# A change to a kernel

A Trainium2 kernel in Tile for eight cores. Each change is traced through the code before it is run; then its result is given, and at the end why.

## The inputs

From the reference program:

~~~python
D_MODEL = 1024
BATCH = 1
SEQ = 256
DEPTH = 1
DEC_BATCH = 1
DEC_SEQ = 1024
PAST_LEN = 128
GLA_HEADS = 4
GLA_DK = 64
GLA_DV = 128
GLA_QK_WIDTH = GLA_HEADS * GLA_DK
GLA_WIDTH = GLA_HEADS * GLA_DV
GLA_GATE_RANK = 16
GLA_GATE_TAU = 16.0
GLA_CHUNK = 64
RWKV_HEAD = 64
RWKV_WIDTH = D_MODEL - GLA_WIDTH
RWKV_HEADS = RWKV_WIDTH // RWKV_HEAD
RWKV_DECAY_RANK = 64
RWKV_AAA_RANK = 64
RWKV_GATE_RANK = 128
RWKV_GN_EPS = 64e-5
MIX_WIDTH = GLA_WIDTH + RWKV_WIDTH
GLA_SPLITS = (GLA_QK_WIDTH, GLA_QK_WIDTH, GLA_WIDTH, GLA_WIDTH, GLA_GATE_RANK, GLA_GATE_RANK)
RWKV_SPLITS = (RWKV_WIDTH, RWKV_WIDTH, RWKV_WIDTH, RWKV_DECAY_RANK, RWKV_DECAY_RANK, RWKV_AAA_RANK, RWKV_GATE_RANK)
GLA_COLS = sum(GLA_SPLITS)
RWKV_COLS = sum(RWKV_SPLITS)
IN_COLS = GLA_COLS + RWKV_COLS
D_FF = 2816
MEM_TOKENS = 256
MEM_HEADS = 4
MEM_HEAD_DIM = D_MODEL // MEM_HEADS
LN_EPS = 1e-5
DEEPNORM_ALPHA = (2.0 * DEPTH) ** 0.25
DEEPNORM_BETA = (8.0 * DEPTH) ** -0.25
~~~

The reference program's inputs, by name, type and shape, before any split over the cores:

~~~text
x_prompt: bfloat16 [1, 256, 1024]
x_sample: bfloat16 [1, 1024, 1024]
mem_prompt: bfloat16 [1, 256, 1024]
mem_sample: bfloat16 [1, 256, 1024]
ffn1_w_in: bfloat16 [1, 1024, 5632]
ffn1_w_out: bfloat16 [1, 2816, 1024]
ln_ffn1_g: bfloat16 [1, 1024]
ln_ffn1_b: bfloat16 [1, 1024]
mix_w_in: bfloat16 [1, 1024, 3424]
gla_gate_up_fwd: bfloat16 [1, 16, 256]
gla_gate_b_fwd: bfloat16 [1, 256]
gla_gate_up_bwd: bfloat16 [1, 16, 256]
gla_gate_b_bwd: bfloat16 [1, 256]
gla_norm_g: bfloat16 [1, 512]
rwkv_mu_prev: bfloat16 [1, 1856]
rwkv_mu_next: bfloat16 [1, 1856]
rwkv_w0_fwd: bfloat16 [1, 512]
rwkv_w_up_fwd: bfloat16 [1, 64, 512]
rwkv_w0_bwd: bfloat16 [1, 512]
rwkv_w_up_bwd: bfloat16 [1, 64, 512]
rwkv_a0: bfloat16 [1, 512]
rwkv_a_up: bfloat16 [1, 64, 512]
rwkv_g_up: bfloat16 [1, 128, 512]
rwkv_k_k: bfloat16 [1, 512]
rwkv_k_a: bfloat16 [1, 512]
rwkv_r_k: bfloat16 [1, 8, 64]
rwkv_lnx_g: bfloat16 [1, 512]
rwkv_lnx_b: bfloat16 [1, 512]
mix_w_out: bfloat16 [1, 1024, 1024]
ln_mix_g: bfloat16 [1, 1024]
ln_mix_b: bfloat16 [1, 1024]
mem_ln_g: bfloat16 [1, 1024]
mem_ln_b: bfloat16 [1, 1024]
ca_w_q: bfloat16 [1, 1024, 1024]
ca_w_kv: bfloat16 [1, 1024, 2048]
ca_w_o: bfloat16 [1, 1024, 1024]
ln_ca_g: bfloat16 [1, 1024]
ln_ca_b: bfloat16 [1, 1024]
ffn2_w_in: bfloat16 [1, 1024, 5632]
ffn2_w_out: bfloat16 [1, 2816, 1024]
ln_ffn2_g: bfloat16 [1, 1024]
ln_ffn2_b: bfloat16 [1, 1024]
~~~

## The kernel

This version passes the check below. Parts that the changes do not touch are left out, as marked.

~~~python
import math
import numpy as np
import ml_dtypes
from concourse import mybir
import concourse.bass as bass
from concourse.replica_groups import get_cc_xor_peer_info
ACT = mybir.ActivationFunctionType
ALU = mybir.AluOpType
BF = mybir.dt.bfloat16
F32 = mybir.dt.float32
HF = mybir.dt.float16
U16 = mybir.dt.uint16
P = 128
GROUPS = [list(range(8))]
ALPHA = 2.0 ** 0.25
NT = 164
NFF = 22
DECAY_SCALE = -math.exp(-0.5)
def input_shard_spec():
    return {}
def _consts():
    cols, parts, off = {}, [], 0
    def add(name, a):
        nonlocal off
        full = np.zeros((P, a.shape[1]), np.float32)
        full[: a.shape[0]] = a
        cols[name] = (off, a.shape[1])
        parts.append(full)
        off += a.shape[1]
# ... lines 30 to 62 left out
def kernel(tc, ins, outs):
    nc = tc.nc
    V, S, T, G = nc.vector, nc.scalar, nc.tensor, nc.gpsimd
# ... lines 66 to 76 left out
    with es:
# ... lines 78 to 80 left out
        def ps(shape, dt=F32, tag="ps", bufs=8):
            return psp.tile(shape, dt, name="ps_" + tag, tag=tag, bufs=bufs)
        def sb(shape, dt, name, tag=None, bufs=1):
            return pool.tile(shape, dt, name=name, tag=tag or name, bufs=bufs)
        def wtile(shape, name):
            return wpool.tile(shape, BF, name=name, tag="w", bufs=5)
        pin = [False]
        def mm(out, lhsT, rhs, start=True, stop=True, **kw):
            i_ = T.matmul(out, lhsT, rhs, start=start, stop=stop, **kw)
            if pin[0]:
                tc.keep_in_program_order(i_)
        def table(name):
            tc.keep_in_program_order(S.preload_act_table_set(name))
        zrhs = sb([P, 512], BF, "zrhs")
        V.memset(zrhs[:], 0.0)
        def warm(n, rhs=None):
            pw = ps([P, 512])
            for _ in range(n):
                tc.keep_in_program_order(T.matmul(pw[:], zrhs[:, 0:P] if rhs is None else rhs, zrhs[:], start=True, stop=True))
        X, XP = ins["x_sample"][0], ins["x_prompt"][0]
# ... lines 101 to 114 left out
        def C(name):
            o, n = ccols[name]
            return ct[:, o : o + n]
        edge = sb([P, 2], F32, "edge")
        nc.scalar.dma_start(out=edge[:], in_=mdram[bass.ds(pida, 1), :, :].rearrange("o p c -> (o p) c"))
        def ffn_in_load(w, c, wt=None):
            if wt is None:
                wt = wtile([P, 8, 2, 256], "win")
            for h in range(2):
                nc.sync.dma_start(
                    out=wt[:, :, h, :],
                    in_=w[:, h * 2816 + c * 256 : h * 2816 + (c + 1) * 256].rearrange("(k p) f -> p k f", p=P),
                )
            return wt
# ... lines 129 to 137 left out
        def vec(which, name, n=None):
            t = (va, vb)[which]
            ap = ins[name][tuple(slice(None) for _ in ins[name].shape)].flatten()
            n = n or ap.shape[0]
            k = n // P
            r0 = row[which]
            (S, G)[which].dma_start(out=t[r0 : r0 + k, :], in_=ap[0 : k * P].rearrange("(r c) -> r c", c=P))
            pcol[name] = (which, r0)
            row[which] += k
# ... lines 147 to 161 left out
        def pv(name, k=0, n=1, rows=slice(0, P)):
            which, r0 = pcol[name]
            return (pva, pvb)[which][rows, r0 + k : r0 + k + n]
# ... lines 165 to 255 left out
            def scale(c):
                sl = slice(2 * c, 2 * c + 2)
                order(V.tensor_tensor(tt[:, sl, 0:n], tt[:, sl, 0:n], rstd[:, 0:n].unsqueeze(1).broadcast_to([P, 2, n]), ALU.mult))
            def affine(k):
                if k in ((1, 3) if pre is None else (1,)):
                    order(G.tensor_scalar(out(k), tt[:, k, 0:n], pv(g, k), pv(b, k), ALU.mult, ALU.add))
                elif k in ((2, 5, 7) if pre is None else (3, 5, 7)):
                    order(S.activation(out(k), tt[:, k, 0:n], ACT.Identity, scale=pv(g, k), bias=pv(b, k)))
                else:
                    order(V.tensor_scalar(out(k), tt[:, k, 0:n], pv(g, k), pv(b, k), ALU.mult, ALU.add))
# ... lines 266 to 278 left out
        def mem_load():
            nc.sync.dma_start(out=ct[:, P : 7 * P], in_=cdram[:, P : 7 * P])
            for s4 in range(4):
                src = (ins["mem_prompt"], ins["mem_sample"])[s4 // 2][0]
                nc.sync.dma_start(out=memt[s4][:], in_=src[(s4 % 2) * P : (s4 % 2 + 1) * P, :])
            for hh in range(2):
                nc.sync.dma_start(
                    out=wkv[:, :, hh * P : (hh + 1) * P],
                    in_=ins["ca_w_kv"][0][:, bass.ds(hh * 1024 + pid * P, P)].rearrange("(k p) f -> p k f", p=P),
                )
        def params():
            for t, o in ((va, pva), (vb, pvb)):
                pt = ps([P, P], BF)
                T.transpose(pt[:], t[:], ident)
                V.tensor_copy(o[:], pt[:])
        def mu_diag():
            mp0, mn0 = pcol["rwkv_mu_prev"][1], pcol["rwkv_mu_next"][1]
            cmu = sb([P, 15], F32, "cmu")
            V.tensor_tensor(cmu[:], pvb[:, mp0 : mp0 + 15], pvb[:, mn0 : mn0 + 15], ALU.add)
            V.tensor_scalar(cmu[:], cmu[:], -1.0, 1.0, ALU.mult, ALU.add)
            for j, (t, o) in enumerate(((pvb, mp0), (cmu, 0), (pvb, mn0))):
                dg = mud[j]
                for i in range(15):
                    if j == 1:
                        S.mul(dg[:, i, :], identH[:], t[:, o + i : o + i + 1])
                    else:
                        G.tensor_scalar(dg[:, i, :], identH[:], t[:, o + i : o + i + 1], None, ALU.mult)
        mag = sb([P, 4, 2], F32, "memag")
        def mem_stats(s4):
            st = sb([P, 2, 6], F32, "memst", bufs=2)
            for hh in range(2):
                V.bn_stats(st[:, hh, :], memt[s4][:, hh * 512 : (hh + 1) * 512])
            V.bn_aggr(mag[:, s4, :], st[:])
        def mem_rstd():
            V.tensor_scalar(mag[:, :, 1], mag[:, :, 1], 1e-5, None, ALU.add)
            S.activation(mag[:, :, 1], mag[:, :, 1], ACT.Ln)
            S.activation(mag[:, :, 1], mag[:, :, 1], ACT.Exp, scale=-0.5)
        def mem_trans(s4):
            mn = sb([P, 1024], HF, "memn", tag=("WU", "bk")[s4 % 2])
            V.tensor_scalar(mn[:], memt[s4][:], mag[:, s4, 0:1], mag[:, s4, 1:2], ALU.subtract, ALU.mult)
            pt = ps([P, 8, P], HF)
            for k in range(8):
                T.transpose(pt[:, k, :], mn[:, k * P : (k + 1) * P], identH[:])
            for k in range(8):
                o = mT[:, k, s4 * P : (s4 + 1) * P]
                if k % 2:
                    S.activation(o, pt[:, k, :], ACT.Identity, scale=pv("mem_ln_g", k), bias=pv("mem_ln_b", k))
                else:
                    V.tensor_scalar(o, pt[:, k, :], pv("mem_ln_g", k), pv("mem_ln_b", k), ALU.mult, ALU.add)
        def mem_k():
            pk = ps([P, 512])
            for k in range(8):
                tc.keep_in_program_order(T.matmul(pk[:], wkv[:, k, 0:P], mT[:, k, :], start=k == 0, stop=k == 7))
            S.copy(kvmine[:, 0:512], pk[:])
        def mem_v():
            pk = ps([P, 4, P])
            for t4 in range(4):
                for k in range(8):
                    tc.keep_in_program_order(T.matmul(pk[:, t4, :], mT[:, k, t4 * P : (t4 + 1) * P], wkv[:, k, P : 2 * P], start=k == 0, stop=k == 7))
            return lambda: S.copy(kvmine[:, 512:1024], pk[:].rearrange("p a b -> p (a b)"))
# ... lines 339 to 396 left out
        def fill():
            evacs.append(mem_v())
        def add_partner(c):
            cs = slice(2 * c, 2 * c + 2)
            V.scalar_tensor_tensor(z1[:, cs, :], zrecv[:, cs, :], 0.5 / ALPHA, z1[:, cs, :], ALU.mult, ALU.add)
# ... lines 402 to 406 left out
        def broadcast(dst, src, sems_name, **kw):
            with tc.collective(replica_groups=GROUPS, shared_outs=[dst], sems=1) as cc:
                (recv,) = cc.sems
                inc = cc.remote_dma_broadcast_einops(dst, src, remote_sem=recv, **kw)
                cc.wait_inc(recv, inc, acquire=[dst])
        mw = ins["mix_w_in"][0]
        def wload(src, c0, n, hold=None):
            wt = wtile([P, 8, 512], "wmix")
            if hold is not None:
                V.tensor_copy(wt[0:1, 0, 0:1], hold)
            nc.sync.dma_start(out=wt[:, :, 0:n], in_=src[:, c0 : c0 + n].rearrange("(k p) f -> p k f", p=P))
            return wt
        wup = sb([P, 2, 512], BF, "wup")
        G.memset(wup[:], 0.0)
        G.dma_start(out=wup[0:64, 0, :], in_=ins["rwkv_w_up_fwd"][0])
        G.dma_start(out=wup[64:128, 1, :], in_=ins["rwkv_w_up_bwd"][0])
        w0 = sb([P, 2, 512], BF, "w0")
        G.memset(w0[:], 0.0)
        G.dma_start(out=w0[0:1, 0, :], in_=ins["rwkv_w0_fwd"][:, :])
        G.dma_start(out=w0[0:1, 1, :], in_=ins["rwkv_w0_bwd"][:, :])
        gup = sb([32, 2, 256], BF, "gup")
        G.memset(gup[:], 0.0)
        G.dma_start(out=gup[0:16, 0, :], in_=ins["gla_gate_up_fwd"][0])
        G.dma_start(out=gup[16:32, 1, :], in_=ins["gla_gate_up_bwd"][0])
        gb0 = sb([32, 2, 256], BF, "gb0")
        G.memset(gb0[:], 0.0)
        G.dma_start(out=gb0[0:1, 0, :], in_=ins["gla_gate_b_fwd"][:, :])
        G.dma_start(out=gb0[0:1, 1, :], in_=ins["gla_gate_b_bwd"][:, :])
        aup = sb([64, 512], BF, "aup")
        G.dma_start(out=aup[:], in_=ins["rwkv_a_up"][0])
        gateup = sb([P, 512], BF, "gateup")
        G.dma_start(out=gateup[:], in_=ins["rwkv_g_up"][0])
        def proj(pp, wt, c0, m):
            for k in range(8):
                mm(pp, wt[:, k, c0 : c0 + m], x1T[:, k, :], k == 0, k == 7)
        pending = []
        def flush(keep=0):
            while len(pending) > keep:
                pending.pop(0)()
# ... lines 446 to 451 left out
            def rest():
                pq = ps([m, n, 162])
                for j in range(n):
                    for o in range(3):
                        mm(pq[:, j, :], mud[o][0:m, idx + j, 0:m], psb[0:m, j, o : o + 162], o == 0, o == 2)
                V.tensor_copy(out, pq[:, :, 0:128])
                V.tensor_copy(out_p, pq[:, :, 130:162])
                if then is not None:
                    then()
            flush()
            pending.append(rest)
        def shift1(wt, c0, idx, m, t, then=None):
            shift(wt, c0, idx, m, 1, t[:, 0:128].unsqueeze(1), t[:, 128:160].unsqueeze(1), then)
# ... lines 465 to 498 left out
        def fill(n=1):
            for _ in range(n):
                if fill_q:
                    fill_q.pop(0)()
# ... lines 503 to 505 left out
            def half_(i):
                if not wt:
                    wt.append(wload(mw, c0, 512, hold))
                pp = ps([P, 2, NT])
                for j in range(2):
                    proj(pp[:, j, :], wt[0], (i + j) * P, P)
                S.mul(o[:, i : i + 2, 0:128], pp[:, :, 1:129], scales[i // 2])
                S.mul(o[:, i : i + 2, 128:160], pp[:, :, 131:163], scales[i // 2])
# ... lines 514 to 516 left out
        def rw_block(c0, idx0, name, mid=None):
            o = sb([P, 4, 160], HF, name)
            wt = wload(mw, 1568 + c0, 512)
            for i in (0, 2):
                if i and mid is not None:
                    mid()
                shift(wt, i * P, idx0 + i, P, 2, o[:, i : i + 2, 0:128], o[:, i : i + 2, 128:160])
            return o
# ... lines 525 to 528 left out
        def gates(src_, n, out_):
            pp = ps([n, 2, 256])
            for d in range(2):
                mm(pp[:, d, :], src_, gup[:, d, :], True, False)
                mm(pp[:, d, :], C("row0")[0:32, 0:n], gb0[:, d, :], False, True)
            ab = sb([P, 2, 256], F32, "la_ab", bufs=2)
            S.activation(ab[0:n], pp[:], ACT.Abs)
            S.activation(ab[0:n], ab[0:n], ACT.Exp, scale=-1.0)
            S.activation(ab[0:n], ab[0:n], ACT.Ln, bias=1.0)
            V.scalar_tensor_tensor(out_[0:n], pp[:], 0.0, ab[0:n], ALU.min, ALU.subtract)
# ... lines 539 to 546 left out
        def kk_1():
            for i in range(4):
                V.tensor_scalar(kkT[:, i, :], krT[:, i, :], pv("rwkv_k_k", i), None, ALU.mult)
            V.tensor_tensor(kq[:], kkT[:], kkT[:], ALU.mult)
            for i in range(4):
                ka1 = sb([P, 1], F32, "ka1", bufs=4)
                V.tensor_scalar(ka1[:], pv("rwkv_k_a", i), -1.0, 1.0, ALU.mult, ALU.add)
                V.tensor_scalar(k2T[:, i, :], aT[:, i, :], pv("rwkv_k_a", i), ka1[:], ALU.mult, ALU.add)
            V.tensor_tensor(k2T[:], k2T[:], krT[:], ALU.mult)
            V.tensor_scalar(nbT[:], aT[:], -1.0, None, ALU.mult)
        def kk_2():
            for i in range(0, 4, 2):
                pp = ps([P, 2, 160])
                mm(pp[:], C("blk64"), kq[:, i : i + 2, :])
                sl = slice(i, i + 2)
                V.tensor_scalar(rn[:, sl, :], pp[:], 1e-24, None, ALU.max)
                S.activation(rn[:, sl, :], rn[:, sl, :], ACT.Ln, scale=2.0 ** 30)
                S.activation(rn[:, sl, :], rn[:, sl, :], ACT.Exp, scale=-0.5, bias=lnb[:])
            for i in range(0, 4, 2):
                sl = slice(i, i + 2)
                V.tensor_tensor(kkT[:, sl, :], kkT[:, sl, :], rn[:, sl, :], ALU.mult)
                V.tensor_tensor(nbT[:, sl, :], nbT[:, sl, :], kkT[:, sl, :], ALU.mult)
# ... lines 569 to 572 left out
        kvall = sb([P, 8, 1024], HF, "kvall", tag="hT")
        broadcast(kvall[:], kvmine[:], "kv", repeat="R p f -> S p R f")
        ar = sb([P, 2, 4, 2, 160], BF, "ar")
        bt = sb([P, 2, 4, 160], BF, "bt")
        kt = sb([P, 2, 4, 160], BF, "kt")
        rho = sb([P, 2, 4, 2], BF, "rho")
        for d in range(2):
            for i in range(4):
# ... lines 581 to 586 left out
                E = sb([P, 322], BF, "E", bufs=4)
# ... lines 588 to 599 left out
        TT = sb([P, 20, P], HF, "TT")
        G.tensor_copy(Tm[:], ident.unsqueeze(1).broadcast_to([P, 20, P]))
        G.tensor_copy(TT[:], ident.unsqueeze(1).broadcast_to([P, 20, P]))
        def lvmask(l, d, n):
            return C(f"lv{l}_{d}").bitcast(U16).unsqueeze(1).broadcast_to([P, n, P])
        def half(ap, l, par):
            return ap.rearrange("p u (b q m) -> p u b q m", q=2, m=1 << l)[:, :, :, par, :]
        def lvh(l, d, par, n):
            v = C(f"lv{l}_{d}").bitcast(U16).rearrange("p (b q m) -> p b q m", q=2, m=1 << l)[:, :, par, :]
            return v.unsqueeze(1).broadcast_to([P, n, 64 >> l, 1 << l])
        def evac_ab(us, n, d, pp):
            V.tensor_tensor(sc[:, us, 0, :], pp, C(f"smask{d}")[:, 0:P].unsqueeze(1).broadcast_to([P, n, P]), ALU.mult)
            V.copy_predicated(half(TT[:, us, :], 0, 1 - d), lvh(0, 1 - d, 1 - d, n), half(pp, 0, 1 - d))
        def special(pp, hp, d, lhs, which):
            hs = slice(hp * 64, hp * 64 + 64)
            for i in range(4):
                qs = slice(i * 32, i * 32 + 32)
                mm(pp[qs, qs], lhs[hs, d, i, 128:160], ar[hs, d, i, which, 128:160], False, True, skip_group_check=True, tile_position=(hp * 64, i * 32))
# ... lines 618 to 623 left out
        def tok_i(i):
            pt = ps([P, 2, 3, P], BF)
            for d in range(2):
                T.transpose(pt[:, d, 0, :], ar[:, d, i, 0, 0:128], ident)
                T.transpose(pt[:, d, 1, :], bt[:, d, i, 0:128], ident)
                T.transpose(pt[:, d, 2, :], kt[:, d, i, 0:128], ident)
            for d in range(2):
                us = slice(d * 8 + 2 * i, d * 8 + 2 * i + 2)
                S.copy(Bt[:, us, 0:64], pt[:, d, 0, :].rearrange("p (a b) -> p a b", a=2))
                S.copy(bk[:, :, us, :], pt[:, d, 1:3, :].rearrange("p q (a b) -> p q a b", a=2))
        def tok_v():
            pt = ps([P, 4, P], HF)
            for i in range(4):
                T.transpose(pt[:, i, :], vT[:, i, 0:128], identH)
            S.copy(vtok[:].rearrange("p a b -> p (a b)"), pt[:].rearrange("p a b -> p (a b)"))
# ... lines 639 to 654 left out
        def vunit(u):
            return vtok[:, u % 8, :] if u < 16 else vpu[:, u % 2, :]
# ... lines 657 to 667 left out
        def px0(parts):
            for u0, n, d in parts:
                px = ps([P, n, 64])
                for u in range(u0, u0 + n):
                    mm(px[:, u - u0, :], sc[:, u, 0, :], half(Tm[:, u : u + 1, :], 0, d)[:, 0])
                V.copy_predicated(half(Tm[:, u0 : u0 + n, :], 0, d), lvh(0, d, d, n), px[:].rearrange("p u (b m) -> p u b m", m=1))
# ... lines 674 to 712 left out
        def rhs_v(g0):
            n = min(8, 20 - g0)
            pp = ps([P, 8, 64])
            for u in range(g0, g0 + n):
                mm(pp[:, u - g0, :], sc[:, u, 1, :], vunit(u))
            S.copy(Bt[:, g0 : g0 + n, 64:128], pp[:, 0:n, :])
# ... lines 719 to 721 left out
        def gla_E(d, i):
# ... lines 723 to 727 left out
            E = sb([P, 162], BF, "Eg", bufs=2)
# ... lines 729 to 736 left out
        def gla_A(hp):
            hs = slice(hp * 64, hp * 64 + 64)
            pp = ps([P, 2, 2, P])
            for d in range(2):
                for i in range(2):
                    mm(pp[:, d, i, :], ktg[hs, d, i, 0:128], qt[hs, d, i, 0:128])
            raw = sb([P, 512], F32, "scr", tag="la_ab", bufs=2)
            S.copy(raw[:], pp[:].rearrange("p a b c -> p (a b c)"))
            rv = raw[:].rearrange("p (a b c) -> p a b c", a=2, b=2)
            for d in range(2):
                G.tensor_tensor(ga[:, hp, d, :, :], rv[:, d], C(f"smask{d}")[:, 256:512].rearrange("p (a b) -> p a b", a=2), ALU.mult)
        def gla_Ap(hp):
            hs = slice(hp * 64, hp * 64 + 64)
            pp = ps([64, 2, 64])
            mm(pp[:].rearrange("p a b -> p (a b)"), C("zeros")[hs, 0:64], C("zeros")[hs, 0:128], True, True)
            for d in range(2):
                for i in range(2):
                    qs = slice(i * 32, i * 32 + 32)
                    mm(pp[qs, d, qs], ktg[hs, d, i, 128:160], qt[hs, d, i, 128:160], False, True, skip_group_check=True, tile_position=(hp * 64, i * 32))
            raw = sb([64, 2, 64], F32, "scrp", bufs=2)
            S.copy(raw[:], pp[:])
            for d in range(2):
                G.tensor_tensor(gap_[:, hp, d, :], raw[:, d, :], C(f"gpm{d}")[0:64, :], ALU.mult)
# ... lines 760 to 778 left out
        def gla_v():
            pth = ps([P, 4, P], HF)
            for i in range(4):
                T.transpose(pth[:, i, :], vgT[:, i, 0:128], identH[:])
            S.copy(vgt[:], pth[:])
            pth = ps([64, 2, P], HF)
            for i in range(2):
                qs = slice(i * 32, i * 32 + 32)
                for hp in range(2):
                    T.transpose(pth[qs, hp, :], vgT[:, 2 * i + hp, 128:160], identH[:])
            S.copy(vgp[:], pth[:])
# ... lines 790 to 792 left out
        def bonus_0():
            tc.keep_in_program_order(G.tensor_tensor(kq[:], rT[:], k2T[:], ALU.mult))
            for i in range(4):
                G.tensor_scalar(bon[:, i, :], kq[:, i, :], pv("rwkv_r_k", i), None, ALU.mult)
        def bonus(i):
            pp = ps([P, 2, 160])
            mm(pp[:], C("blk64"), bon[:, i : i + 2, :])
            S.copy(bonv[:, i : i + 2, :], pp[:])
            G.tensor_tensor(bonv[:, i : i + 2, :], bonv[:, i : i + 2, :], vT[:, i : i + 2, :], ALU.mult)
        def gate_i(i):
            pp = ps([P, 2, 160])
            for j in range(2):
                mm(pp[:, j, :], gateup[:, (i + j) * P : (i + j + 1) * P], gdT[:])
            S.mul(gateT[:, i : i + 2, :], pp[:], 1.0 / ALPHA)
        FS = 388
        send1 = wpool.tile([P, 8, FS], BF, name="send1", tag="w", bufs=5)
# ... lines 809 to 812 left out
        def o_local():
            po = ps([P, 4, P])
            pop = ps([P, 4, 32])
            for h in range(4):
                i, hp = h // 2, h % 2
                for d in range(2):
                    mm(po[:, h, :], vgt[:, h, :], ga[:, hp, d, i, :], d == 0 and h == 0, True, **kw)
            for hp in range(2):
                for d in range(2):
                    mm(pop[:].rearrange("p (i q) t -> p q i t", q=2)[:, hp], vgp[:, hp, :], gap_[:, hp, d, :].rearrange("p (a b) -> p a b", a=2), hp == 0 and d == 0, True, **kw)
            S.copy(oT[:, :, 0:128], po[:])
            S.copy(oT[:, :, 128:160], pop[:])
        gs = sb([P, 4, 160], F32, "gs", tag="rn")
        def silu_g(i):
            sl = slice(i, i + 2)
            G.tensor_scalar(gs[:, sl, :], ggn[:, sl, :], -80.0, None, ALU.max)
            S.activation(gs[:, sl, :], gs[:, sl, :], ACT.Exp, scale=-1.0)
            S.activation(gs[:, sl, :], gs[:, sl, :], ACT.Ln, bias=1.0)
            S.activation(gs[:, sl, :], gs[:, sl, :], ACT.Exp, scale=-1.0)
            for j in range(i, i + 2):
                V.scalar_tensor_tensor(ggn[:, j, :], ggn[:, j, :], pv("gla_norm_g", j), gs[:, j, :], ALU.mult, ALU.mult)
        def pay_rho():
            pr = ps([P, 8, 2])
            for d in range(2):
                for h in range(8):
                    mm(pr[d * 64 : d * 64 + 64, h, :], ident[:, (h % 2) * 64 : (h % 2) * 64 + 64], rho[:, d, h // 2, :])
            S.copy(send1[:, :, 128:258:129], pr[:])
        def pay_gla(sq_):
            pg_ = ps([P, 4, P])
            for d in range(2):
                ds_ = slice(d * 64, d * 64 + 64)
                for h in range(4):
                    i, hp = h // 2, h % 2
                    if sq_ == 0:
                        mm(pg_[ds_, h, :], kgt[:, d, h, :], vgt[:, h, :])
                    else:
                        mm(pg_[ds_, h, :], kgb[:, d, hp, i, :], vgp[:, hp, :])
            S.copy(sgl[:, :, sq_, 258:386], pg_[:])
        def pay_rhog():
            pr = ps([P, 4, 2])
            for d in range(2):
                for h in range(4):
                    mm(pr[d * 64 : d * 64 + 64, h, :], ident[:, (h % 2) * 64 : (h % 2) * 64 + 64], rhog[:, d, h // 2, :])
            S.copy(sgl[:, :, :, 386], pr[:])
        from functools import partial
        fill_q.append(lambda: gates(ggT[:, 0:128], 128, laS))
        fill_q.append(lambda: gates(ggT[:, 128:160], 32, laP))
        ggn = plain_block(1024, "ggn", (1.0, 1.0))
        gg_q = [fill_q.pop(), fill_q.pop()][::-1]
        def rest2(j):
            rest_scores((2 * j, 2 * j + 1))
        bonus_0()
        late = [partial(bonus, 0), partial(gate_i, 0), partial(bonus, 2), partial(gate_i, 2), o_local]
        others = [[gg_q[0]], [gg_q[1]], [partial(tok_i, 2)], [partial(tok_i, 3)],
                  [partial(gla_A, 0), gla_v], [partial(gla_A, 1), gla_k], [tok_v], [tok_p, partial(silu_g, 0)],
                  [partial(gla_Ap, 0), partial(gla_Ap, 1)], [pay_rho, pay_rhog], [partial(silu_g, 2), partial(pay_gla, 0)]]
        others = others[:8] + [others[8] + others[9], others[10]]
        for j in range(10):
            fill_q.append(partial(rest2, j))
            if j == 2:
                fill_q.extend(partial(gla_E, d_, i_) for d_ in range(2) for i_ in range(2))
            fill_q.extend(others[j])
        fill_q.insert(-2, partial(rhs_v, 0))
        fill_q.insert(-2, partial(rhs_v, 8))
        fill_q.append(partial(rhs_v, 16))
        slots = [35]
        def fill_slot():
            n = -(-len(fill_q) // max(1, slots[0]))
            slots[0] -= 1
            fill(n)
            if slots[0] % 2 == 1 and 4 < slots[0] < 29:
                warm(1)
        Xb = sb([P, 20, P], HF, "Xb")
        G.memset(Xb[:], 0.0)
        tgroups = [[(0, 8, 0)], [(8, 8, 1)], [(16, 2, 0), (18, 2, 1)]]
        for l in range(7):
            act = [g_ for g_ in tgroups if not (g_[0][0] >= 16 and l >= 5)]
            def tview(t):
                return t[:].rearrange("p u (b m) -> p u b m", m=1 << l)
            for gi_, parts in enumerate(act):
                if l == 0 and gi_ == 0:
                    fill_slot()
                    continue
                nn = sum(p_[1] for p_ in parts)
                u00 = parts[0][0]
                px = ps([P, nn, 64])
                for u0, n, d in parts:
                    for u in range(u0, u0 + n):
                        mm(px[:, u - u00, :], sc[:, u, 0, :], half(Tm[:, u : u + 1, :], l, d)[:, 0])
                for u0, n, d in parts:
                    if l == 0:
                        V.copy_predicated(half(Tm[:, u0 : u0 + n, :], l, d), lvh(l, d, d, n), tview(px)[:, u0 - u00 : u0 - u00 + n])
                    else:
                        S.copy(half(Xb[:, u0 : u0 + n, :], l, d), tview(px)[:, u0 - u00 : u0 - u00 + n])
                fill_slot()
            if l == 0:
                continue
            for parts in act:
                last = l == 6 or (parts[0][0] >= 16 and l == 4)
                nn = sum(p_[1] for p_ in parts)
                u00 = parts[0][0]
                if not last:
                    pa = ps([P, nn, 64])
                    for u0, n, d in parts:
                        for u in range(u0, u0 + n):
                            mm(pa[:, u - u00, :], TT[:, u, :], half(Xb[:, u : u + 1, :], l, d)[:, 0])
                    for u0, n, d in parts:
                        V.copy_predicated(half(Tm[:, u0 : u0 + n, :], l, d), lvh(l, d, d, n), tview(pa)[:, u0 - u00 : u0 - u00 + n])
                pb = ps([P, nn, 64])
                for u0, n, d in parts:
                    for u in range(u0, u0 + n):
                        mm(pb[:, u - u00, :], Xb[:, u, :], half(TT[:, u : u + 1, :], l, 1 - d)[:, 0])
                for u0, n, d in parts:
                    V.copy_predicated(half(TT[:, u0 : u0 + n, :], l, 1 - d), lvh(l, 1 - d, 1 - d, n), tview(pb)[:, u0 - u00 : u0 - u00 + n])
                fill_slot()
        fill(99)
        groups = [(0, 4, 0), (4, 4, 0), (8, 4, 1), (12, 4, 1), (16, 2, 0), (18, 2, 1)]
        WU = sb([P, 20, P], BF, "WU")
        for u0, n, d in groups:
            pp = ps([P, n, P])
            for u in range(u0, u0 + n):
                mm(pp[:, u - u0, :], TT[:, u, :], Bt[:, u, :])
            (S.copy if u0 % 8 == 0 else V.tensor_copy)(WU[:, u0 : u0 + n, :], pp[:])
            if u0 == 4:
                pay_gla(1)
        recv1 = sb([P, 8, FS], BF, "recv1", tag="TT")
        rid = sb([P, 8, 64], BF, "rid", tag="aT")
        for hp in range(2):
            G.tensor_copy(rid[hp * 64 : hp * 64 + 64, :, :], ident[hp * 64 : hp * 64 + 64, hp * 64 : hp * 64 + 64].unsqueeze(1).broadcast_to([64, 8, 64]))
        for sq_ in range(2):
            pm_ = ps([P, 8, 64])
            mm(pm_[:].rearrange("p a b -> p (a b)"), ident, rid[:].rearrange("p a b -> p (a b)"), True, True)
            pg_ = ps([P, 8, 64])
            for h in range(8):
                i, hp = h // 2, h % 2
                us = [d * 8 + h if sq_ == 0 else 16 + d * 2 + hp for d in range(2)]
                btk, ktk = ([bk[:, q, us[d], :] if sq_ == 0 else bkbd[:, q, d * 2 + hp, i, :] for d in range(2)] for q in range(2))
                for d in range(2):
                    mm(pm_[d * 64 : d * 64 + 64, h, :], WU[:, us[d], 0:64], btk[d], False, True, skip_group_check=True)
                for d in range(2):
                    mm(pg_[d * 64 : d * 64 + 64, h, :], btk[d], WU[:, us[d], 64:128], True, False)
                for d in range(2):
                    mm(pg_[d * 64 : d * 64 + 64, h, :], ktk[d], vunit(us[d]), False, True)
            S.copy(send1[:, :, sq_ * 129 : sq_ * 129 + 64], pm_[:])
            V.tensor_copy(send1[:, :, sq_ * 129 + 64 : sq_ * 129 + 128], pg_[:])
        broadcast(recv1[:], send1[:], "a2a1", rearrange="R p S f -> S p R f")
        QT = sb([P, 8, 160], BF, "QT", tag="Bt")
        for h0 in (0, 4):
            pp = ps([P, 4, P])
            for d in range(2):
                ds_ = slice(d * 64, d * 64 + 64)
                for h in range(h0, h0 + 4):
                    i, hp = h // 2, h % 2
                    u = d * 8 + h
                    mm(pp[ds_, h - h0, :], WU[:, u, 0:64], sc[:, u, 2, :], True, False)
                    mm(pp[ds_, h - h0, :], ident[:, hp * 64 : hp * 64 + 64], ar[:, d, i, 1, 0:128], False, True)
            S.copy(QT[:, h0 : h0 + 4, 0:128], pp[:])
        pp = ps([P, 2, 4, 32])
        for d in range(2):
            ds_ = slice(d * 64, d * 64 + 64)
            for hp in range(2):
                u = 16 + d * 2 + hp
                mm(pp[ds_, hp, :, :], WU[:, u, 0:64], sc[:, u, 2, :].rearrange("p (a b) -> p a b", a=4), True, False)
                mm(pp[ds_, hp, :, :], ident[:, hp * 64 : hp * 64 + 64], ar[:, d, :, 1, 128:160], False, True)
        S.copy(QT[:, :, 128:160].rearrange("p (i q) t -> p q i t", q=2), pp[:])
        qsh = sb([P, 4, 160], BF, "qsh")
        for i in range(2):
            pp = ps([P, 2, 160])
            for d in range(2):
                for hp in range(2):
                    mm(pp[d * 64 : d * 64 + 64, hp, :], ident[:, hp * 64 : hp * 64 + 64], qt[:, d, i, :])
            S.copy(qsh[:, 2 * i : 2 * i + 2, :], pp[:])
        yT = sb([P, 4, 160], HF, "yT", tag="krT")
        py = ps([P, 4, P])
        pyp = ps([P, 4, 32])
        def halves_mm(fn):
            for hp in range(2):
                fn(hp, slice(hp * 64, hp * 64 + 64))
        for i in range(4):
            for d in range(2):
                u = d * 8 + 2 * i
                halves_mm(lambda hp, os_: mm(py[os_, i, :], WU[:, u + hp, 64:128], sc[:, u + hp, 2, :], d == 0 and i == 0, True, **kw))
                halves_mm(lambda hp, os_: mm(py[os_, i, :], vtok[:, 2 * i + hp, :], sc[:, u + hp, 3, :], False, True, **kw))
        for d in range(2):
            u = 16 + d * 2
            halves_mm(lambda hp, os_: mm(pyp[os_, :, :].rearrange("p a b -> p (a b)"), WU[:, u + hp, 64:128], sc[:, u + hp, 2, :], d == 0, True, **kw))
            halves_mm(lambda hp, os_: mm(pyp[os_, :, :].rearrange("p a b -> p (a b)"), vpu[:, hp, :], sc[:, u + hp, 3, :], False, True, **kw))
        V.tensor_copy(yT[:, :, 0:128], py[:])
        V.tensor_copy(yT[:, :, 128:160], pyp[:])
        send2 = sb([P, 8, 256], BF, "send2", tag="Xb")
        recv2 = sb([P, 8, 256], BF, "recv2", tag="bk")
        G.memset(send2[0:64, 0, :], 0.0)
        G.memset(send2[64:128, 7, :], 0.0)
        cp = sb([P, 7, 2], F32, "cp")
        cpg = sb([P, 7], F32, "cpg")
        for sq_ in range(2):
            o = sq_ * 129 + 128
            V.tensor_tensor(cp[:, :, sq_], recv1[:, 0:7, o], recv1[:, 1:8, o], ALU.mult)
        V.tensor_tensor(cpg[:], recv1[:, 0:7, 386], recv1[:, 1:8, 386], ALU.mult)
        Fg = sb([P, 2, P], F32, "Fg")
        pin[0] = True
        for m in range(7):
            for d in range(2):
                ds_ = slice(d * 64, d * 64 + 64)
                n = m if d == 0 else 7 - m
                nx = m + 1 if d == 0 else 6 - m
                ci = min(n, nx)
                pp = ps([P, 2, 64])
                for sq_ in range(2):
                    o = sq_ * 129
                    mm(pp[ds_, sq_, :], rid[ds_, 0, :], recv1[ds_, n, o + 64 : o + 128], True, m == 0)
                    if m:
                        mm(pp[ds_, sq_, :], recv1[ds_, n, o : o + 64], send2[ds_, n, sq_ * 64 : sq_ * 64 + 64], False, True)
                V.tensor_tensor(send2[ds_, nx, 0:128].rearrange("p (a b) -> p a b", a=2), pp[ds_, :, :],
                                cp[ds_, ci, :].unsqueeze(2).broadcast_to([64, 2, 64]), ALU.mult)
                kv = recv1[ds_, n, 258:386]
                if m == 0:
                    S.mul(send2[ds_, nx, 128:256], kv, cpg[ds_, ci : ci + 1])
                    V.tensor_copy(Fg[ds_, 0, :], kv)
                else:
                    cprev = ci - 1 if d == 0 else ci + 1
                    V.scalar_tensor_tensor(Fg[ds_, m % 2, :], Fg[ds_, (m - 1) % 2, :], cpg[ds_, cprev : cprev + 1], kv, ALU.mult, ALU.add)
                    S.mul(send2[ds_, nx, 128:256], Fg[ds_, m % 2, :], cpg[ds_, ci : ci + 1])
        broadcast(recv2[:], send2[:], "a2a2", rearrange="R p S f -> S p R f")
        for f in late:
            f()
        wpre = sb([P, 2, 8, 2, 256], BF, "wpre", tag="sc")
        for c in range(2):
            ffn_in_load(ins["ffn2_w_in"][0], 9 + c, wpre[:, c])
        pin[0] = False
        ggy = sb([P, 4, 160], HF, "ggy", tag="kq")
        eps_t = sb([P, 2], F32, "eps_t")
        V.memset(eps_t[:, 0:1], 1e-5 * ALPHA ** 2)
        V.memset(eps_t[:, 1:2], 64e-5)
        for i in range(4):
            V.tensor_scalar(ggy[:, i, :], gateT[:, i, :], pv("rwkv_lnx_g", i), None, ALU.mult)
            V.scalar_tensor_tensor(bonv[:, i, :], bonv[:, i, :], pv("rwkv_lnx_b", i), gateT[:, i, :], ALU.add, ALU.mult)
        warm(6)
        order = tc.keep_in_program_order
        py = ps([P, 4, P])
        pyp = ps([P, 4, 32])
        po = ps([P, 4, P])
        pop = ps([P, 4, 32])
        for big, small, loc in ((py, pyp, yT), (po, pop, oT)):
            mm(big[:], identH[:], loc[:, :, 0:128], True, True, skip_group_check=True)
            mm(small[:], identH[:], loc[:, :, 128:160], True, True, skip_group_check=True)
        for i in range(4):
            for hp in range(2):
                os_ = slice(hp * 64, hp * 64 + 64)
                h = 2 * i + hp
                mm(py[os_, i, :], recv2[:, h, 0:64], QT[:, h, 0:128], False, True, skip_group_check=True)
                mm(pyp[os_, i, :], recv2[:, h, 64:128], QT[:, h, 128:160], False, True, skip_group_check=True)
        for h in range(4):
            mm(po[:, h, :], recv2[:, h * 2, 128:256], qsh[:, h, 0:128], False, True, skip_group_check=True)
            mm(pop[:, h, :], recv2[:, h * 2 + 1, 128:256], qsh[:, h, 128:160], False, True, skip_group_check=True)
        yq = sb([P, 4, 160], BF, "yq", tag="rT")
        oq = sb([P, 4, 160], BF, "oq", tag="bon")
        lr = sb([P, 4, 160], F32, "lr", tag="rn")
        lrb = sb([P, 4, 160], HF, "lrb", tag="nbT")
        yv = sb([P, 4, 160], F32, "yv", tag="Xb")
        yr = sb([P, 4, 160], HF, "yr", tag="k2T")
        mixT = sb([P, 8, 160], HF, "mixT")
        halves = (slice(0, 2), slice(2, 4))
        order(V.tensor_copy(yT[:, :, 0:128], py[:]))
        order(S.copy(yT[:, :, 128:160], pyp[:]))
        yc = [ps([P, 2, 160]) for _ in range(2)]
        for e, sl in enumerate(halves):
            mm(yc[e][:], C("cen64"), yT[:, sl, :])
            order(S.activation(yq[:, sl, :], yc[e][:], ACT.Square))
        order(V.tensor_copy(oT[:, :, 0:128], po[:]))
        order(V.tensor_copy(oT[:, :, 128:160], pop[:]))
        warm(2)
        pq = [ps([P, 2, 160]) for _ in range(2)]
        for e, sl in enumerate(halves):
            mm(pq[e][:], C("blk64m"), yq[:, sl, :])
            order(S.activation(yv[:, sl, :], pq[e][:], ACT.Ln, bias=eps_t[:, 1:2]))
        order(V.tensor_tensor(oq[:], oT[:], oT[:], ALU.mult))
        for e, sl in enumerate(halves):
            order(S.activation(yr[:, sl, :], yv[:, sl, :], ACT.Exp, scale=-0.5))
            order(V.tensor_tensor(yT[:, sl, :], yc[e][:], ggy[:, sl, :], ALU.mult))
        pg_ = [ps([P, 2, 160]) for _ in range(2)]
        for e, sl in enumerate(halves):
            mm(pg_[e][:], C("ones128"), oq[:, sl, :])
        for e, sl in enumerate(halves):
            order(V.tensor_tensor(yT[:, sl, :], yT[:, sl, :], yr[:, sl, :], ALU.mult))
            order(V.tensor_tensor(mixT[:, 4 + 2 * e : 6 + 2 * e, :], yT[:, sl, :], bonv[:, sl, :], ALU.add))
        for e, sl in enumerate(halves):
            order(S.activation(lr[:, sl, :], pg_[e][:], ACT.Ln, scale=ALPHA ** 2, bias=eps_t[:, 0:1]))
        ppm = [ps([P, n_, 160]) for n_ in (2, 2, 2, 1, 1)]
        for pp, k0 in zip(ppm, (0, 2, 4, 6, 7)):
            k1 = k0 + pp.shape[1]
            mm(pp[:, :, 0:128], identH[:], x1T[:, k0:k1, 1:129], True, True, skip_group_check=True)
            mm(pp[:, :, 128:160], identH[:], x1T[:, k0:k1, 131:163], False, True, skip_group_check=True)
        order(V.tensor_tensor(oT[:], oT[:], ggn[:], ALU.mult))
        for e, sl in enumerate(halves):
            order(S.activation(lrb[:, sl, :], lr[:, sl, :], ACT.Exp, scale=-0.5))
            order(V.tensor_tensor(mixT[:, sl, :], oT[:, sl, :], lrb[:, sl, :], ALU.mult))
        def square_proj(w, src, evac, split, fine=False, pps=None):
            wts = [wload(w, c * 512, 512) for c in range(2)]
            fresh = pps is None
            pps = pps or [ps([P, 2, 160]) for _ in range(4 - fine)]
            tail = [ps([P, 1, 160]) for _ in range(2)] if fine and fresh else None
            if fine and not fresh:
                tail = pps[3:]
            for kr in split:
                for q in range(4):
                    for j in range(2):
                        dst = tail[j][:, 0, :] if fine and q == 3 else pps[q][:, j, :]
                        for k in kr:
                            first = fresh and k == split[0][0] and (j == 0 or (fine and q == 3))
                            mm(dst, wts[q // 2][:, k, ((q % 2) * 2 + j) * P : ((q % 2) * 2 + j + 1) * P], src[:, k, :],
                               first, True, skip_group_check=True)
                        if kr is split[1] and fine and q == 3:
                            evac(6 + j, tail[j][:])
                    if kr is split[1] and not (fine and q == 3):
                        evac(q * 2, pps[q][:])
                    if fine and kr is split[1] and q == 2:
                        pin[0] = True
        z2 = sb([P, 8, NT], HF, "z")
        def z_mix(k0, pp):
            k1 = k0 + pp.shape[1]
            (S.copy if k0 % 4 == 0 else V.tensor_copy)(z2[:, k0:k1, 0:160], pp)
        square_proj(ins["mix_w_out"][0], mixT, z_mix, (range(4, 8), range(4)), True, ppm)
        x2T = sb([P, 8, 160], HF, "x2T", tag="WU")
        layer_norm(z2, 160, "ln_mix_g", "ln_mix_b", lambda k: x2T[:, k, :], 1e-5 / ALPHA ** 2)
        qT = sb([P, 8, 160], HF, "qT", tag="bt")
        order = tc.keep_in_program_order
        Ps = sb([P, 4, 256], HF, "Ps")
        Pp = sb([P, 256], HF, "Pp")
        mx = sb([P, 8], F32, "mx")
        sm = sb([P, 8], F32, "sm")
        PT = sb([P, 4, 2, 160], HF, "PT", tag="ar")
        oaT = sb([P, 8, 160], HF, "oaT", tag="kt")
        kvv = kvall[:, :, 512:1024].rearrange("p r (t c) -> p r t c", t=4)
        score = {}
        def probs(u):
            return Ps[:, u, :] if u < 4 else Pp[:]
        def scores(u):
            pp = score[u] = ps([P, 256])
            if u < 4:
                for kk in range(2):
                    k = 2 * u + kk
                    mm(pp[:], qT[:, k, 0:128], kvall[:, k, 256:512], kk == 0, kk == 1)
            else:
                for h in range(4):
                    for kk in range(2):
                        k = 2 * h + kk
                        mm(pp[h * 32 : h * 32 + 32, :], qT[:, k, 128:160], kvall[:, k, 0:256], kk == 0, kk == 1, tile_position=(0, h * 32))
            order(V.tensor_reduce(mx[:, u : u + 1], pp[:], mybir.AxisListType.X, ALU.max, negate=True))
            order(S.activation(probs(u), pp[:], ACT.Exp, bias=mx[:, u : u + 1], accum_out=sm[:, u : u + 1]))
        def scaled(u):
            order(V.reciprocal(sm[:, u : u + 1], sm[:, u : u + 1]))
            order(V.tensor_scalar(probs(u), probs(u), sm[:, u : u + 1], None, ALU.mult))
        def trans(u):
            pt = ps([P, 2, P], HF)
            for t in range(2):
                T.transpose(pt[:, t, :], probs(u)[:, t * P : (t + 1) * P], identH[:])
            if u < 2:
                order(V.tensor_copy(PT[:, u, :, 0:128], pt[:]))
            elif u < 4:
                order(S.copy(PT[:, u, :, 0:128], pt[:]))
            else:
                order(V.tensor_copy(PT[:, :, :, 128:160].rearrange("p h m t -> p m h t"), pt[:].rearrange("p m (h t) -> p m h t", h=4)))
        def values(h):
            pp = ps([P, 2, P])
            for kk in range(2):
                for mt_ in range(2):
                    mm(pp[:, kk, :], kvv[:, 2 * h + kk, 2 + mt_, :], PT[:, h, mt_, 0:128], kk == 0 and mt_ == 0, True, skip_group_check=True)
            (S.copy if h in (1, 2) else V.tensor_copy)(oaT[:, 2 * h : 2 * h + 2, 0:128], pp[:])
        def q_evac(k0, pp):
            h = k0 // 2
            order(S.mul(qT[:, k0 : k0 + 2, :], pp, 1.0 / 16))
            if h > 0:
                scores(h - 1)
            if h > 1:
                scaled(h - 2)
            if h > 2:
                trans(h - 3)
        square_proj(ins["ca_w_q"][0], x2T, q_evac, (range(4), range(4, 8)))
        scores(4)
        scaled(2)
        trans(1)
        scores(3)
        values(0)
        trans(2)
        scaled(4)
        scaled(3)
        values(1)
        warm(2)
        trans(4)
        warm(1)
        trans(3)
        pp = ps([P, 8, 32])
        for k in range(8):
            for mt_ in range(2):
                mm(pp[:, k, :], kvv[:, k, mt_, :], PT[:, k // 2, mt_, 128:160], k == 0 and mt_ == 0, True, skip_group_check=True)
        order(V.tensor_copy(oaT[:, :, 128:160], pp[:]))
        values(2)
        values(3)
        z3 = sb([P, 8, NT], HF, "z")
        def z_ca(k0, pp):
            k1 = k0 + pp.shape[1]
            V.scalar_tensor_tensor(z3[:, k0:k1, 0:160], pp, 1.0 / ALPHA, x2T[:, k0:k1, :], ALU.mult, ALU.add)
        square_proj(ins["ca_w_o"][0], oaT, z_ca, (range(4), range(4, 8)), True)
        x3T = sb([P, 8, 160], HF, "x3T", tag="rn")
        layer_norm(z3, 160, "ln_ca_g", "ln_ca_b", lambda k: x3T[:, k, :], 1e-5 / ALPHA ** 2)
        table("silu_and_others")
        groups = [(0, 64, 2), (64, 64, 2), (128, 32, 4)]
        gb = [sb([P, 2, 512], BF, "gb2", tag="Tm"), sb([P, 2, 256], BF, "gb4", tag="Bt")]
        comb = sb([P, 2, P], F32, "comb", tag="Xb")
        for w_, (n, nq) in enumerate(((64, 2), (32, 4))):
            for e, nm in enumerate(("ln_ffn2_g", "ln_ffn2_b")):
                ap = ins[nm][tuple(slice(None) for _ in ins[nm].shape)].flatten().rearrange("(o c) -> o c", o=1)
                F = 1024 // nq
                for q in range(nq):
                    G.dma_start(out=gb[w_][q * n : q * n + n, e, :], in_=ap[:, q * F : q * F + F].broadcast_to([n, F]))
            G.tensor_copy(comb[:, w_, :], C(("comb64", "comb32")[w_]))
        eps4 = sb([P, 1], F32, "eps4")
        V.memset(eps4[:], 1e-5 / ALPHA ** 2)
        w_in, w_out = ins["ffn2_w_in"][0], ins["ffn2_w_out"][0]
        hT = sb([P, NFF, NT], HF, "hT")
        for c in range(11):
# ... lines 1235 to 1253 left out
        def grp_mm(g, lhs, rhs, f0, w, q, start=False):
            t0, n, nq = groups[g]
            mm(pg4[g][q * n : q * n + n, f0 : f0 + w], lhs[:, t0 : t0 + n], rhs, start, True, skip_group_check=True, tile_position=(0, q * n))
# ... lines 1257 to 1268 left out
        def norm1(g):
            st = sums[g] = [sb([P, s_], F32, f"st4_{i}", bufs=1 + i // 3) for i, s_ in enumerate((6, 2, 2, 1))]
            if g == 2:
                order(S.activation(junk[:], pg4[g][:], ACT.Identity, accum_out=st[0][:, 0:1]))
                order(S.activation(junk[:], pg4[g][:], ACT.Square, accum_out=st[1][:, 0:1]))
                return
            order(V.bn_stats(out=st[0][:], in_=pg4[g][:]))
            order(V.bn_aggr(out=st[1][:], in_=st[0][:]))
            order(V.scalar_tensor_tensor(st[1][:, 1:2], st[1][:, 0:1], st[1][:, 0:1], st[1][:, 1:2], ALU.mult, ALU.add))
# ... lines 1278 to 1298 left out
        for g, (t0, n, nq) in enumerate(groups):
            F = 1024 // nq
# ... lines 1301 to 1339 left out
~~~

## The check

Each version is built for the chip and then run in the instruction-level simulator with its race detector on. The run must end, and the outputs must be finite and agree with the reference within bounds. A version can fail by a data race, a semaphore race, a deadlock, NaN or inf, wrong values, a read of memory that it has not written, or a refusal by the build. The simulator fills memory that was never written with NaN and refuses most reads of bytes that still belong to an earlier tile. Tile gives a tile its slot at its first write; tiles of one tag take their slots in the order in which the code first writes them, while other ready work may be reordered; a deadlock over slots is found when the kernel is built.

## Change 1, to the kernel above

~~~diff
--- before.py
+++ after.py
@@ -1028,10 +1028,10 @@
                 kv = recv1[ds_, n, 258:386]
                 if m == 0:
                     S.mul(send2[ds_, nx, 128:256], kv, cpg[ds_, ci : ci + 1])
-                    V.tensor_copy(Fg[ds_, 0, :], kv)
+                    (V, G)[d].tensor_copy(Fg[ds_, 0, :], kv)
                 else:
                     cprev = ci - 1 if d == 0 else ci + 1
-                    V.scalar_tensor_tensor(Fg[ds_, m % 2, :], Fg[ds_, (m - 1) % 2, :], cpg[ds_, cprev : cprev + 1], kv, ALU.mult, ALU.add)
+                    (V, G)[d].scalar_tensor_tensor(Fg[ds_, m % 2, :], Fg[ds_, (m - 1) % 2, :], cpg[ds_, cprev : cprev + 1], kv, ALU.mult, ALU.add)
                     S.mul(send2[ds_, nx, 128:256], Fg[ds_, m % 2, :], cpg[ds_, ci : ci + 1])
         broadcast(recv2[:], send2[:], "a2a2", rearrange="R p S f -> S p R f")
         for f in late:
~~~

### Trace

1. The diff has two hunks inside the `for m in range(7)` / `for d in range(2)` scan.
   - `V.tensor_copy(Fg[ds_, 0, :], kv)` becomes `(V, G)[d].tensor_copy(...)`: at m == 0, d == 1 the copy into `Fg[64:128, 0, :]` moves to GpSimd.
   - `V.scalar_tensor_tensor(Fg[ds_, m % 2, :], ...)` becomes `(V, G)[d].scalar_tensor_tensor(...)`: for m = 1..6, d == 1 the fused multiply-add on partitions 64..127 moves to GpSimd.
   - Tiles touched: `Fg` [128, 2, 128] F32, `recv1` BF (tag "TT"), `cpg` [128, 7] F32. No tag, shape, semaphore or PSUM tile changes.

2. Memory legality. GpSimd cannot access PSUM. For d = 1 the operands are `Fg[64:128, ...]`, `cpg[64:128, cprev:cprev+1]` and `kv = recv1[64:128, n, 258:386]`. `Fg` and `cpg` come from `sb(...)`, `recv1` from `sb(..., tag="TT")`; all are SBUF. The PSUM tile `pp` is read only by `V.tensor_tensor(send2[...], pp[ds_, :, :], ...)`, which stays on V. No PSUM operand reaches G.

3. Indices, d = 1. m = 0: n = 7, nx = 6, ci = 6; the copy reads `recv1[64:128, 7, 258:386]` into slot 0. m = 1: n = 6, nx = 5, ci = 5, cprev = 6; slot 1 = slot 0 * cpg[6] + recv1[6]. m = 3: n = 4, ci = 3, cprev = 4; slot 1 from slot 0. m = 6: n = 1, nx = 0, ci = 0, cprev = 1; slot 0 from slot 1. The widths are 128 on `Fg` and `kv`, and 258:386 lies inside FS = 388. The arithmetic is the same as before.

4. Are there reads of unwritten bytes? Slot 0 upper half is written at m = 0 by G before the m = 1 read; slot 1 is written at m = 1 before m = 2 reads it. `cpg[:]` is written on all partitions by `V.tensor_tensor(cpg[:], recv1[:, 0:7, 386], ...)`. `recv1` is filled by the broadcast with `acquire=[dst]`. Every byte is covered.

5. Does moving the writer lose an order? Chain at d = 1: G writes Fg slot m % 2, `S.mul(send2[64:128, nx, 128:256], Fg[...])` reads it, and two trips later G overwrites that slot. These are accesses through tiles, from which Tile tracks RAW, WAR and WAW and generates semaphores. G→G through Fg: the Trainium skill's GPSIMD page warns that consecutive Pool instructions are not a barrier between cores, when a core reads partitions another core wrote. Here partitions 64..127 are read and written by the same instruction rows, so cores 4 to 7 keep their own slices, and Tile tracks this dependency as well. No critical section surrounds the loop. Closed.

6. Does V's half now clash with G's half in the same tile? V touches partitions 0..63 of `Fg`, G touches 64..127: disjoint bytes. Both read `cpg` and `recv1` without writing them. The shared SBUF port is a lock that blocks, a time effect only.

7. Does `scalar_tensor_tensor` exist for G with this form? Printed lines use G for `tensor_scalar`, `tensor_tensor`, `tensor_copy` and `memset`; every printed `scalar_tensor_tensor` is on V. The scalar is a [64, 1] F32 pointer, as in `G.tensor_scalar(out(k), tt[:, k, 0:n], pv(g, k), pv(b, k), ...)`, which already takes pointer scalars. Mixed dtypes: in0 F32, in1 BF, out F32; `G.tensor_tensor(bonv[...], ..., vT[...])` and `G.tensor_tensor(ga[...], rv, C(...))` already take elementwise operands on G. The Trainium skill does not say whether this fused opcode is carried by GpSimd; its common-operations list is not an exclusion list. This remains the open residue, with no printed line that refuses it.

8. Start partitions: 64 for all SBUF inputs of the d = 1 instruction, 0 for the d = 0 ones. The two-quadrant hazard needs inputs that start in different quadrants, and it concerns the Vector engine, so it does not arise.

9. Neighbours on G and slot cycles. Before the loop G issues memsets of `send2` and, earlier, the `rid` copies and bonus work. After it, `late` contains `bonus`, whose G multiplies need S copies of a matmul and `vT`. `pin[0] = True` pins only `mm` calls; G's new instructions are unpinned and wait on recv1, cpg and the previous G step. G waits on S only for WAR at slot reuse (`S.mul` of trip m − 2), which waits on G's write of m − 2: acyclic. No tile is allocated or retired differently. The broadcast of `send2` waits on all writers, still V, S and G's memset; Fg's last value at m = 6 feeds `S.mul` into nx = 0 and thus the send.

10. Weighing. Values, indices, coverage and ordering all close. The riskiest new access is G's fused multiply-add on `Fg[64:128]`, closed for order by tile tracking and for memory by the SBUF origins of `Fg`, `cpg` and `recv1`. A build refusal of the opcode on GpSimd is the only remaining way to fail, unsupported by any printed line. The forecast is a pass.

Verdict before the run: it passes the check (chance of passing: 77 in 100).

### Result

The version was refused by the build.

~~~text
ValueError: I-3295: Engine Pool is invalid for TensorScalarPtr instruction. Must be DVE. A scalar_tensor_tensor runs only on the Vector engine (DVE), and the compiler refuses the program. Use nc.vector.scalar_tensor_tensor
~~~

## Trying a fix

The message refuses a `scalar_tensor_tensor` placed on Pool: as `TensorScalarPtr` it must be on DVE. Step 7 left this opcode open. The only printed line that puts it on GpSimd is `(V, G)[d].scalar_tensor_tensor(Fg[ds_, m % 2, :], ...)`, where d = 1 selects G for m = 1 to 6, six instructions. The changed `tensor_copy` line is a different operation, and GpSimd copies are printed elsewhere. To keep the d = 1 recurrence on G, a repair has to form slot times `cpg` plus `kv` without the fused operation. `G.tensor_scalar` with a pointer scalar and `G.tensor_tensor` are both printed forms, so a product followed by an add supplies it. For d = 0 the fused operation stays on V.

~~~diff
--- before.py
+++ after.py
@@ -1032,5 +1032,9 @@
                 else:
                     cprev = ci - 1 if d == 0 else ci + 1
-                    (V, G)[d].scalar_tensor_tensor(Fg[ds_, m % 2, :], Fg[ds_, (m - 1) % 2, :], cpg[ds_, cprev : cprev + 1], kv, ALU.mult, ALU.add)
+                    if d == 0:
+                        V.scalar_tensor_tensor(Fg[ds_, m % 2, :], Fg[ds_, (m - 1) % 2, :], cpg[ds_, cprev : cprev + 1], kv, ALU.mult, ALU.add)
+                    else:
+                        G.tensor_scalar(Fg[ds_, m % 2, :], Fg[ds_, (m - 1) % 2, :], cpg[ds_, cprev : cprev + 1], None, ALU.mult)
+                        G.tensor_tensor(Fg[ds_, m % 2, :], Fg[ds_, m % 2, :], kv, ALU.add)
                     S.mul(send2[ds_, nx, 128:256], Fg[ds_, m % 2, :], cpg[ds_, ci : ci + 1])
         broadcast(recv2[:], send2[:], "a2a2", rearrange="R p S f -> S p R f")
~~~

No fused operation remains on Pool. The product goes to the other `Fg` slot in F32, and the add updates that slot in place before `S.mul` reads it, so values change at most by rounding. All operands are in SBUF and start at partition 64, so each core keeps its own rows, and Tile orders the steps. No tile or byte is added. The remaining risk is a refusal of the F32 and BF operand mix, which the `ga` line already uses. Chance of passing: 91 in 100.

The patched version passed the check.

The run confirms that the split product and add pass the build, the race detector and the value bounds; the patched version was not run on a chip. It cures the fault for the check: GpSimd still does the d = 1 scan, giving up only the fused step there. The forecast's BF operand in the `ga` line rests on the left-out declaration of `ct`, so it is likely, not shown. The code shows no other place to mend.

## Why change 1 failed

The builder ties the operation to an engine: the fused two-tensor form is accepted only on the Vector engine, whatever memory, dtype or shape its operands have. The rule comes from the message. Before the change, the lines were protected because the scan, like every other printed `scalar_tensor_tensor`, ran on `V`. A per-partition pointer operand alone is not what is refused: the patched version runs `G.tensor_scalar` with one.

On a chip. The build refuses this version, so no program exists and nothing reaches a chip.

The trace in hindsight. Step 7 went wrong. It asked the right question, noted that "every printed `scalar_tensor_tensor` is on V", and then fell back on "its common-operations list is not an exclusion list". Legality was argued from `G.tensor_scalar` with pointer scalars and `G.tensor_tensor` with mixed dtypes, which are different instructions; neither shows that GpSimd has the fused one. Step 10 then treated a missing refusal as support for a pass. The printed code gave a strong hint beforehand: `G` runs a pointer `tensor_scalar` in `affine` and `tensor_tensor` in `bonus`, while no `scalar_tensor_tensor` stands on `G`. That is evidence, not proof; the proof is the builder's engine rule.

Step 5 is also loose: "the same instruction rows" is given as the reason the cores keep their slices. What holds is that both accesses start at partition 64, so the count of cores from the start partition agrees; counted so, 64 partitions fall to the first four cores, not to "cores 4 to 7" as the step says. Step 1 miscounts: the diff has one hunk with two changed lines, not two hunks. Neither point decides the result.

To carry over. When a change moves an instruction to GpSimd, check that this very operation is allowed on that engine; legal `tensor_scalar` and `tensor_tensor` calls there say nothing of the fused `scalar_tensor_tensor`, which the builder accepts only on the Vector engine.
